# A change to a kernel

A Trainium2 kernel in raw Bass. Each change is traced through the code before it is run; then its result is given, and at the end why.

## The inputs

From the reference program:

~~~python
D_MODEL = 1024
BATCH = 1
SEQ = 1024
DEPTH = 2
GRID_W = 64
CTX_LEN = 256
RMS_EPS = 1e-6
DN_HEADS = 4
DN_DK = 128
DN_DV = 128
DN_CHUNK = 64
QKV_CONV = 3
SC_WIDTH = 512
SC_CONV = 3
DN_QK_W = DN_HEADS * DN_DK
DN_V_W = DN_HEADS * DN_DV
QKV_W = 2 * DN_QK_W + DN_V_W
C_GATE = QKV_W
C_ALPHA = C_GATE + DN_V_W
C_BETA = C_ALPHA + 2 * DN_HEADS
C_SC = C_BETA + 2 * DN_HEADS
IN0_COLS = C_SC + 3 * SC_WIDTH
MIX0_WIDTH = DN_V_W + SC_WIDTH
ATT_HEADS = 16
ATT_KV_HEADS = 4
GQA_GROUP = ATT_HEADS // ATT_KV_HEADS
ATT_HD = 64
WINDOW = 128
Q_BLOCK = 128
ROPE_BASE = 10000.0
IN1_COLS = (ATT_HEADS + 2 * ATT_KV_HEADS) * ATT_HD
MIX1_WIDTH = ATT_HEADS * ATT_HD
N_GROUPS = 4
EXPERTS_PER_GROUP = 8
N_EXPERTS = N_GROUPS * EXPERTS_PER_GROUP
TOP_K = 2
D_EXPERT = 512
MOE_BLOCK = 128
N_EVEN = (DEPTH + 1) // 2
N_ODD = DEPTH // 2
kernel_name = 'hybrid_deltanet_shortconv_swa_hmoe_prefix_dit'
F32 = jnp.float32
_drawn_inputs = setup_inputs
def setup_inputs(seed: int = 0) -> dict:
    key = jax.random.key(seed)
    ks = jax.random.split(key, 24)
    D = D_MODEL
    def nrm(k, shape, fan):
        return jax.random.normal(k, shape, F32) * (fan ** -0.5)
    def std(k, shape):
        return jax.random.normal(k, shape, F32)
    dt = jnp.exp(jax.random.uniform(ks[13], (N_EVEN, 2, DN_HEADS), F32,
                                    minval=math.log(1e-3), maxval=math.log(1e-1)))
    return {
        'x': std(ks[0], (BATCH, SEQ, D)),
        'c': std(ks[1], (BATCH, D)),
        'ctx': std(ks[2], (BATCH, CTX_LEN, D)),
        'c_ctx': std(ks[3], (D,)),
        'ada_w': nrm(ks[4], (DEPTH, D, 6 * D), D),
        'ada_b': 0.02 * std(ks[5], (DEPTH, 6 * D)),
        'norm_mix': 1.0 + 0.1 * std(ks[6], (DEPTH, D)),
        'norm_ffn': 1.0 + 0.1 * std(ks[7], (DEPTH, D)),
        'norm_final': 1.0 + 0.1 * std(ks[8], (D,)),
        'ab_w_in': nrm(ks[9], (N_EVEN, D, IN0_COLS), D),
        'ab_conv_qkv': nrm(ks[10], (N_EVEN, QKV_CONV, QKV_W), QKV_CONV),
        'ab_conv_sc': nrm(ks[11], (N_EVEN, SC_CONV, SC_WIDTH), SC_CONV),
        'ab_a_log': jnp.log(jax.random.uniform(ks[12], (N_EVEN, 2, DN_HEADS), F32, minval=1.0, maxval=16.0)),
        'ab_dt_bias': dt + jnp.log(-jnp.expm1(-dt)),
        'ab_out_norm': 1.0 + 0.1 * std(ks[14], (N_EVEN, DN_DV)),
        'ab_w_out': nrm(ks[15], (N_EVEN, MIX0_WIDTH, D), MIX0_WIDTH),
        'at_w_in': nrm(ks[16], (N_ODD, D, IN1_COLS), D),
        'at_sink': 0.5 * std(ks[17], (N_ODD, ATT_HEADS)),
        'at_w_out': nrm(ks[18], (N_ODD, MIX1_WIDTH, D), MIX1_WIDTH),
        'moe_w_group': nrm(ks[19], (DEPTH, D, N_GROUPS), D),
        'moe_w_expert': nrm(ks[20], (DEPTH, D, N_EXPERTS), D),
        'moe_w1': nrm(ks[21], (DEPTH, N_EXPERTS, D, D_EXPERT), D),
        'moe_w3': nrm(ks[22], (DEPTH, N_EXPERTS, D, D_EXPERT), D),
        'moe_w2': nrm(ks[23], (DEPTH, N_EXPERTS, D_EXPERT, D), D_EXPERT),
    }
def setup_inputs(seed=0):
    import zlib
    import numpy as np
    out = dict(_drawn_inputs(seed))
    spreads = {}
    factors = {'at_sink': 8.0}
    for name, (base, spread) in spreads.items():
        noise = np.random.default_rng([zlib.crc32(name.encode()), seed]).standard_normal(out[name].shape)
        drawn = base * np.exp(spread * noise) if base else spread * noise
        out[name] = jnp.asarray(drawn.astype(out[name].dtype))
    for name, factor in factors.items():
        out[name] = (out[name] * factor).astype(out[name].dtype)
    return out
~~~

## The kernel

This version passes the check below. Parts that the changes do not touch are left out, as marked.

~~~python
from contextlib import ExitStack, contextmanager
import numpy as np
import concourse.bass as bass
import concourse.mybir as mybir
F32 = mybir.dt.float32
I32 = mybir.dt.int32
U32 = mybir.dt.uint32
ACT = mybir.ActivationFunctionType
ALU = mybir.AluOpType
AX = mybir.AxisListType
P = 128
D = 1024
KC = D // P
SEQ, CTX = 1024, 256
TOK = SEQ + CTX
NT = TOK // P
CT = CTX // P
LT = SEQ // P
EPS = 1e-6
NH = 4
W0 = NH * P
ATT_H, ATT_KV, HD = 16, 4, 64
# ... lines 23 to 30 left out
UNIT = P // 2
MAXP = ((2 * TOK + NE * (UNIT - 1)) // UNIT + 1) // 2
# ... lines 33 to 35 left out
def primed(n):
    return n + PRIME
PADTOK = TOK + 4
LAT0 = CTX + 2
SPANS = ((0, CTX), (CTX, 512), (CTX + 512, 512))
class Steps:
    def __init__(self, eng, sem, per=0):
        self.eng, self.sem, self.per, self.base, self.n = eng, sem, per, 0, 0
# ... lines 44 to 64 left out
    def sb(self, name, shape, dt=F32):
        self.ids += 1
        return self.scopes[-1].enter_context(self.nc.sbuf_tensor(f"{name}_{self.ids}", list(shape), dt))
    def sem(self, name, start=PRIME):
        self.ids += 1
        sem = self.nc.alloc_semaphore(f"{name}_{self.ids}")
        self.sems[-1].append(sem)
        if start:
            self.unprimed.append(sem)
        return sem
    def block(self):
        for sem in self.unprimed:
# ... lines 77 to 80 left out
class Early:
    def __init__(self, k, name, order):
        self.src, self.order = k.dram[name][0].rearrange("(j p) n -> p j n", p=P), order
        self.w = k.sb(name, [P, KC, 512 * len(order)])
        self.w_in = k.sem(f"{name}_in")
        self.all_in = 16 * len(order)
    def load(self, sp):
        for g in self.order:
            at = slice(g * 512, (g + 1) * 512)
# ... lines 90 to 92 left out
def modulation(k, l, block=None, banks_free=None):
# ... lines 94 to 97 left out
    c = k.sb("c", [P, 2, KC])
    sc = k.sb("silu_c", [P, KC, 2])
    w = k.sb("ada_w", [P, KC, Q * NW])
    rows, bias, norms = k.sb("rows", [P, GR, NW]), k.sb("bias", [P, GR, NW]), k.sb("norms", [P, NW])
    c_in, c_silu, consts_in = k.sem("c_in", 0), k.sem("c_silu", 0), k.sem("consts_in", 0)
    w_in = [k.sem(f"ada_w_in{j}", 0) for j in range(KC)]
# ... lines 104 to 110 left out
    def _(sp):
# ... lines 112 to 114 left out
        for g in range(GR):
            for j in range(KC):
                if g:
                    sp.wait_ge(piece_used, (g - 1) * KC + j + 1)
                sp.dma_start(w[:, j, :], src[l, g, :, j, :]).then_inc(w_in[j], 16)
    if l == 0:
        @block.gpsimd
        def _(pool):
            pool.dma_start(k.eye[:], dr["const_eye"]).then_inc(h_in, 16)
            pool.dma_start(k.tri[:], dr["const_tri"].rearrange("d p n -> p d n")).then_inc(h_in, 16)
            pool.dma_start(k.H[:, 0:CT, :], dr["ctx"].rearrange("b (t p) d -> p (b t) d", p=P)).then_inc(h_in, 16)
            pool.dma_start(k.H[:, CT:NT, :], dr["x"].rearrange("b (t p) d -> p (b t) d", p=P)).then_inc(h_in, 16)
# ... lines 127 to 130 left out
    def _(pe):
        pe.wait_ge(c_silu, 1)
        for g in range(GR):
# ... lines 134 to 137 left out
            for j in range(KC):
                pe.wait_ge(w_in[j], (g + 1) * 16)
                for q in RQ:
                    mm = pe.matmul(bank(g, q)[32 * q:32 * q + 2, :], sc[:, j, :],
                                   w[:, j, q * NW:(q + 1) * NW], start=(j == 0), stop=(j == KC - 1))
                mm.then_inc(piece_used, 1)
# ... lines 144 to 161 left out
    def _(dve):
        dve.wait_ge(consts_in, 16 * 16)
        for g in range(GR):
            dve.wait_ge(piece_used, (g + 1) * KC)
            for q in RQ:
                on = slice(32 * q, 32 * q + 2)
                nc.vector.tensor_tensor(rows[on, g, :], bank(g, q)[on, :], bias[on, g, :], ALU.add).then_inc(run_taken, 1)
            for q in RQ:
                if (g, q) in scales:
                    on = slice(32 * q, 32 * q + 2)
# ... lines 172 to 175 left out
    row = k.dram["mods"][l, v:v + 1, m * D:(m + 1) * D]
    eng.dma_start(dst, row.to_broadcast([P, D])).then_inc(done, 16)
def norm_mod(k, l, which, first, aT=None, logits=None, early=None):
# ... lines 179 to 191 left out
    NL = GROUPS + NE
    if moe:
        wr = k.sb("w_route", [P, KC, NL])
        fT = k.sb("fT", [P, 2, KC, P])
# ... lines 196 to 222 left out
    def _(act):
        for n, t in enumerate(t for t in range(first, NT) if t % 3 != 2):
# ... lines 225 to 229 left out
        def body(i, n, v):
            for u in range(2):
# ... lines 232 to 234 left out
                for half in range(2):
# ... lines 236 to 238 left out
                    else:
                        dst = aT[:, 4 * half:4 * half + 4, ds(i * (2 * P) + u * P, P)]
                    nc.scalar.copy(dst, src).then_inc(aT_ready, 1)
            if moe:
                for u in range(2):
                    act.wait_ge(logits_ready, primed(2 + 2 * n + u + 1))
                    nc.scalar.copy(logits[:, ds(i * 2 + u - first, 1), :].rearrange("p a e -> p (a e)"),
                                   k.bank[4 + u][:, 0:NL]).then_inc(logits_taken, 1)
        passes(act, body)
    @block.vector
    def _(dve):
        mine = [t for t in range(first, NT) if t % 3 == 2]
        for n, t in enumerate(mine):
            if n:
                dve.wait_ge(dve_sums, primed(n))
            nc.vector.tensor_tensor_reduce(out=sq[:, 2, :], in0=H[:, t, :], in1=H[:, t, :], scale=1.0, scalar=0.0,
                                           op0=ALU.mult, op1=ALU.add, accum_out=rstd[:, t:t + 1]).then_inc(dve_sums, 1)
        dve.wait_ge(dve_sums, primed(len(mine)))
        dve.wait_ge(sumsq_ready, primed(NT - first - len(mine)))
        nc.vector.tensor_scalar(rstd[:, first:], rstd[:, first:], 1.0 / D, EPS, ALU.mult, ALU.add).then_inc(mean_ready, 1)
        dve.wait_ge(root_ready, primed(1))
        nc.vector.reciprocal(rstd[:, first:], rstd[:, first:]).then_inc(rstd_ready, 1)
        dve.wait_ge(rstd_ready, primed(1))
        dve.wait_ge(rows_in, primed(16 * (2 * len(vs) + 2 * moe)))
        st = Steps(dve, order, 2)
        def body(i, n, v):
            st.at(n)
            for u in range(2):
                r = rstd[:, ds(i * 2 + u, 1)]
                dve.wait_ge(a_turned, primed(2 + 2 * n + u - 1))
                if moe:
                    dve.wait_ge(a_stored[u], primed(n * 16))
                st.link(nc.vector.scalar_tensor_tensor(
                    out=a[u][:], in0=H[:, ds(i * 2 + u, 1), :].rearrange("p a d -> p (a d)"), scalar=r,
                    in1=A[:, v, :], op0=ALU.mult, op1=ALU.mult))
                nc.vector.tensor_tensor(a[u][:], a[u][:], S[:, v, :], ALU.add).then_inc(a_ready, 1)
            st.end()
        passes(dve, body)
    @block.tensor
    def _(pe):
        pe.sem_inc(a_turned, 2)
        if moe:
            pe.sem_inc(logits_ready, 2)
        def body(i, n, v):
            pe.wait_ge(aT_ready, primed(4 * n))
            for u in range(2):
                pe.wait_ge(a_ready, primed(2 * n + u + 1))
                for c in range(KC):
                    t = pe.transpose(k.bank[2 * u + c // 4][:, (c % 4) * P:(c % 4 + 1) * P],
                                     a[u][:, c * P:(c + 1) * P], k.eye[:])
                t.then_inc(a_turned, 1)
            if moe:
                pe.wait_ge(logits_taken, primed(2 * n))
                for u in range(2):
                    pe.wait_ge(aT_ready, primed(4 * n + 2 * u + 2))
                    for c in range(KC):
                        mm = pe.matmul(k.bank[4 + u][:, 0:NL], fT[:, u, c, :], wr[:, c, :],
                                       start=(c == 0), stop=(c == KC - 1))
                    mm.then_inc(logits_ready, 1)
        passes(pe, body)
def project0(k, aT):
    nc, dr = k.nc, k.dram
    PARTS = 7
    QC, ALPHA = 3 * W0, 4 * W0
    SC = ALPHA + 4 * NH
    COLS = (0, W0, 2 * W0, QC, SC + W0, SC + 2 * W0, SC)
    w = [k.sb(f"w{j}", [P, KC, P]) for j in range(PARTS)]
    wab = k.sb("w_ab", [P, KC, 4 * NH])
    cq = k.sb("conv_qkv", [P, 3, 3 * NH])
    csc = k.sb("conv_sc", [P, 3, NH])
    x = k.sb("x_raw", [P, PADTOK])
    y = k.sb("y", [P, PADTOK])
    z = k.sb("z", [P, PADTOK])
    bt = k.sb("by_token", [P, NT, P])
    ones, zero = k.sb("ones", [P, P]), k.sb("zero", [P, D])
    zero_set, cleared = k.sem("zero_set"), k.sem("cleared", 0)
    r = k.sb("inv_norm", [P, 2, 512])
    w_in = [k.sem(f"w_in{j}") for j in range(PARTS)]
    w_used = [k.sem(f"w_used{j}") for j in range(PARTS)]
    wab_in = k.sem("w_ab_in")
    consts_in, ones_set, pads_set = k.sem("consts_in"), k.sem("ones_set"), k.sem("pads_set")
# ... lines 320 to 326 stand in the diff
    bt_free = k.sem("bt_free")
    turn_taken, bt_stored = k.sem("turn_taken"), k.sem("bt_stored", 0)
    order, root_ready = k.sem("dve_order"), k.sem("root_ready")
# ... lines 330 to 335 stand in the diff
    @block.sync
    def _(sp):
        sp.dma_start(wab[:], dr["ab_w_in"][0, :, ALPHA:SC].rearrange("(j p) n -> p j n", p=P)).then_inc(wab_in, 16)
        src = dr["ab_w_in"][0].rearrange("(j p) n -> p j n", p=P)
        for j in range(PARTS):
            sp.dma_start(w[j][:], src[:, :, COLS[j]:COLS[j] + P]).then_inc(w_in[j], 16)
            if j == 1:
                for t in range(3):
                    sp.dma_start(cq[:, t, :], dr["ab_conv_qkv"][0, t].rearrange("(c p) -> p c", p=P),
                                 allow_slow_non_contiguous=True).then_inc(consts_in, 16)
                    sp.dma_start(csc[:, t, :], dr["ab_conv_sc"][0, t].rearrange("(c p) -> p c", p=P),
                                 allow_slow_non_contiguous=True).then_inc(consts_in, 16)
        with sp.Fori(1, NH) as h:
            for j in range(PARTS):
                sp.wait_ge(z_ready[j % 2], primed((h - 1) * CNT[j % 2] + use(j) + 1))
                sp.dma_start(w[j][:], src[:, :, ds(h * P + COLS[j], P)]).then_inc(w_in[j], 16)
    def store_channels(eng, part, h):
        out = dr["heads"][part]
        eng.dma_start(out[0:CT, :, ds(h * P, P)].rearrange("t p n -> p t n"),
                      z[:, 0:CTX].rearrange("p (t n) -> p t n", n=P)).then_inc(y_stored, 16)
        eng.dma_start(out[CT:NT, :, ds(h * P, P)].rearrange("t p n -> p t n"),
                      z[:, LAT0:LAT0 + SEQ].rearrange("p (t n) -> p t n", n=P)).then_inc(y_stored, 16)
    @block.gpsimd
    def _(pool):
        nc.gpsimd.memset(ones[:], 1.0).then_inc(ones_set, 1)
        nc.gpsimd.memset(zero[:], 0.0).then_inc(zero_set, 1)
        pool.wait_ge(zero_set, primed(1))
        more = dr["moe_y"][2 * NT * P:SLOTS, :].rearrange("(b p) d -> p b d", p=P)
        pool.dma_start(more, zero[:].unsqueeze(1).to_broadcast([P, MAXP - 2 * NT, D])).then_inc(cleared, 16)
        with pool.Fori(0, NH) as h:
            for n, part in enumerate((0, 1)):
                pool.wait_ge(y_ready, primed(h * 2 + n + 1))
                store_channels(pool, part, h)
            for n, part in enumerate((2, 3)):
                pool.wait_ge(turn_taken, primed(h * 6 + 3 * n + 3))
                pool.dma_start(dr["heads"][part, :, :, ds(h * P, P)].rearrange("t p n -> p t n"),
                               bt[:]).then_inc(bt_stored, 16)
                pool.wait_ge(bt_stored, h * 32 + 16 * n + 16)
                pool.sem_inc(bt_free, 1)
        pool.wait_ge(y_stored, NH * 64)
        pool.wait_ge(bt_stored, NH * 32)
        pool.wait_ge(cleared, 16)
    @block.tensor
# ... lines 379 to 387 stand in the diff
        def part(h, j):
            s = j % 2
            pe.wait_ge(w_in[j], primed((h + 1) * 16))
            pe.wait_ge(z_copied[s], primed(h * COPIED[s] + use(j)))
            pe.wait_ge(z_gated[s], primed(h))
            for n, (at, width) in enumerate(SPANS):
                for c in range(KC):
                    mm = pe.matmul(k.bank[3 * s + n][:, 0:width], w[j][:, c, :], aT[:, c, at:at + width],
                                   start=(c == 0), stop=(c == KC - 1))
            mm.then_inc(z_ready[s], 1)
        def aux(h, m):
            pe.wait_ge(norm_taken, primed(h * 6 + min(max(m - 1, 0), 6)))
            pe.wait_ge(turn_taken, primed(h * 6 + max(m - 7, 0)))
            return k.bank[6 + m % 2]
        def norms(h, n):
            pe.wait_ge(sq_ready, primed(h * 2 + n + 1))
            for s, (at, width) in enumerate(SPANS):
                at += 2 if s else 0
                pe.matmul(aux(h, 3 * n + s)[:, 0:width], ones[:], y[:, at:at + width],
                          start=True, stop=True).then_inc(norm_ready, 1)
        def turns(h, n):
            if n == 0:
                pe.wait_ge(y_ready, primed(h * 2 + 2))
            else:
                pe.wait_ge(silu_ready, primed(h * 3 + 3))
            for g in range(3):
                to = aux(h, 6 + 3 * n + g)
                for q in range(min(4, NT - 4 * g)):
                    t = 4 * g + q
                    at = t * P + (2 if t >= CT else 0)
                    mm = pe.transpose(to[:, q * P:(q + 1) * P], z[:, at:at + P], k.eye[:])
                mm.then_inc(norm_ready, 1)
        with pe.Fori(0, NH) as h:
            part(h, 0)
            part(h, 1)
            norms(h, 0)
            part(h, 2)
            norms(h, 1)
            part(h, 3)
            turns(h, 0)
            part(h, 4)
# ... lines 429 to 438 stand in the diff
            act.wait_ge(z_ready[s], primed(h * CNT[s] + use(j) + 1))
            for n, (at, width) in enumerate(SPANS):
                at += 3 if n else 1
                c = nc.scalar.copy(dst[:, at:at + width], k.bank[3 * s + n][:, 0:width])
            c.then_inc(z_copied[s], 1)
        def silu(h, n):
            act.wait_ge(conv_ready, primed(h * 4 + n + 1))
            nc.scalar.activation(z[:, 0:PADTOK - 2], y[:, 0:PADTOK - 2], ACT.Silu).then_inc(silu_ready, 1)
        def square(h, n):
            act.wait_ge(silu_ready, primed(h * 3 + n + 1))
            nc.scalar.activation(y[:, 0:PADTOK - 2], z[:, 0:PADTOK - 2], ACT.Square).then_inc(sq_ready, 1)
            for s, (_, width) in enumerate(SPANS):
                m = 3 * n + s
                act.wait_ge(norm_taken, primed(h * 6 + m + 1))
                nc.scalar.activation(r[:, m % 2, 0:width], r[:, m % 2, 0:width], ACT.Sqrt).then_inc(root_ready, 1)
        def take_turns(h, n):
            act.wait_ge(bt_free, primed(h * 2 + n))
            for g in range(3):
                act.wait_ge(norm_ready, primed(h * AUX + 6 + 3 * n + g + 1))
                tiles = min(4, NT - 4 * g)
                nc.scalar.copy(bt[:, 4 * g:4 * g + tiles, :].rearrange("p t n -> p (t n)"),
                               k.bank[6 + g % 2 if n == 0 else 7 - g % 2][:, 0:tiles * P]).then_inc(turn_taken, 1)
        with act.Fori(0, NH) as h:
            raw(h, 0, x)
            act.wait_ge(z_gated[1], primed(h))
            silu(h, 0)
            square(h, 0)
            act.wait_ge(conv_ready, primed(h * 4 + 1))
            raw(h, 1, x)
            act.wait_ge(y_stored, h * 64 + 32)
            silu(h, 1)
            square(h, 1)
            raw(h, 2, x)
            act.wait_ge(z_ready[1], primed(h * CNT[1] + use(3) + 1))
            for m, (at, width) in enumerate(SPANS):
                c = nc.scalar.activation(k.gate[:, ds(h, 1), at:at + width].rearrange("p a n -> p (a n)"),
                                         k.bank[3 + m][:, 0:width], ACT.Silu)
            c.then_inc(z_copied[1], 1)
            take_turns(h, 0)
            act.wait_ge(y_stored, h * 64 + 64)
# ... lines 479 to 484 stand in the diff
            m = nc.vector.memset(x[:, at:at + (2 if at == CTX + 1 else 1)], 0.0)
        m.then_inc(pads_set, 1)
        dve.wait_ge(consts_in, primed(16 * 6))
        st = Steps(dve, order, 4 * 2 + 2 * 5)
        N = PADTOK - 2
        def conv(h, taps, col):
            c = taps[:, :, ds(h + col, 1)].rearrange("p t a -> p (t a)")
            st.link(nc.vector.tensor_scalar(y[:, 0:N], x[:, 0:N], c[:, 0:1], None, ALU.mult))
            st.link(nc.vector.scalar_tensor_tensor(out=y[:, 0:N], in0=x[:, 1:N + 1], scalar=c[:, 1:2],
                                                   in1=y[:, 0:N], op0=ALU.mult, op1=ALU.add))
            nc.vector.scalar_tensor_tensor(out=y[:, 0:N], in0=x[:, 2:N + 2], scalar=c[:, 2:3],
                                           in1=y[:, 0:N], op0=ALU.mult, op1=ALU.add).then_inc(conv_ready, 1)
        def normalise(h, n, scale):
            for s, (at, width) in enumerate(SPANS):
                at += 2 if s else 0
                m = 3 * n + s
                dve.wait_ge(norm_ready, primed(h * AUX + m + 1))
                nc.vector.tensor_scalar(r[:, m % 2, 0:width], k.bank[6 + m % 2][:, 0:width], EPS, None,
                                        ALU.add).then_inc(norm_taken, 1)
                dve.wait_ge(root_ready, primed(h * 6 + m + 1))
                st.link(nc.vector.reciprocal(r[:, m % 2, 0:width], r[:, m % 2, 0:width]))
                c = nc.vector.scalar_tensor_tensor(out=z[:, at:at + width], in0=z[:, at:at + width],
                                                   scalar=scale, in1=r[:, m % 2, 0:width], op0=ALU.mult, op1=ALU.mult)
                if s < 2:
                    st.link(c)
            c.then_inc(y_ready, 1)
        with dve.Fori(0, NH) as h:
            st.at(h)
            dve.wait_ge(z_copied[0], primed(h * 3 + 1))
            conv(h, cq, 0)
            normalise(h, 0, P ** -0.5)
            dve.wait_ge(z_copied[1], primed(h * 2 + 1))
            conv(h, cq, NH)
            normalise(h, 1, 1.0)
            dve.wait_ge(z_copied[0], primed(h * 3 + 2))
            conv(h, cq, 2 * NH)
            dve.wait_ge(z_copied[0], primed(h * 3 + 3))
            dve.wait_ge(z_ready[1], primed(h * CNT[1] + 3))
            for n, (at, width) in enumerate(SPANS):
                at += 3 if n else 1
                c = nc.vector.tensor_tensor(x[:, at:at + width], z[:, at:at + width],
                                            k.bank[3 + n][:, 0:width], ALU.mult)
            c.then_inc(z_gated[1], 1)
            dve.wait_ge(z_gated[1], primed(h + 1))
            dve.wait_ge(silu_ready, primed(h * 3 + 3))
            conv(h, csc, 0)
            dve.wait_ge(conv_ready, primed(h * 4 + 4))
            dve.wait_ge(z_ready[0], primed(h * CNT[0] + 4))
            for n, (at, width) in enumerate(SPANS):
                c = nc.vector.tensor_tensor(k.short[:, ds(h, 1), at:at + width].rearrange("p a n -> p (a n)"),
                                            y[:, at + (2 if n else 0):at + (2 if n else 0) + width],
                                            k.bank[n][:, 0:width], ALU.mult)
            c.then_inc(z_gated[0], 1)
            st.end()
def delta_scan(k, oT):
    nc, dr = k.nc, k.dram
    R2 = range(2)
    merge = k.sb("merge", [P, 2, LEVELS, P])
    ones = k.sb("ones", [P, P])
    alog = k.sb("a_log", [P, 2 * NH])
    dtb = k.sb("dt_bias", [P, 2 * NH])
    ST = [P, NT, 2 * NH]
    la, beta, g, tot = k.sb("log_a", ST), k.sb("beta", ST), k.sb("g", ST), k.sb("g_total", ST)
    beg, kdec, egl, tmp = k.sb("beta_eg", ST), k.sb("k_decay", ST), k.sb("eg_total", ST), k.sb("tmp", ST)
    def per_dir(name):
        return [k.sb(f"{name}{d}", [P, NH, P]) for d in R2]
    def per_step(name):
        return [[k.sb(f"{name}{d}{u}", [P, NH, P]) for u in R2] for d in R2]
    KT, QT, K, V = per_step("KT"), per_step("QT"), per_step("K"), per_dir("V")
    GU, BI, Dc, EG = per_dir("g_rows_in"), per_dir("b_rows_in"), per_dir("decay"), per_dir("eg_rows")
    Dm, AT, KQ = per_dir("decay_masked"), per_dir("AT"), per_dir("KQ")
    DB = k.sb("decay_beta", [P, NH, P])
    T, TT, Pm, QTd = per_dir("T"), per_dir("TT"), per_dir("A_T_off"), per_dir("QT_decayed")
    VB, R, VN, VD, S = per_dir("V_beta"), per_dir("R"), per_dir("v_new"), per_dir("v_decayed"), per_dir("S")
    consts_in, ones_set, state_set, stats = k.sem("consts_in"), k.sem("ones_set"), k.sem("state_set"), k.sem("stats")
    prep_act, prep_pe, prep_order = k.sem("prep_act"), k.sem("prep_pe"), k.sem("prep_order")
    def sems(name):
        return [k.sem(f"{name}{d}") for d in R2]
    tile_in, rows_in = [[k.sem(f"tile_in{d}{u}") for u in R2] for d in R2], sems("rows_in")
    v_in = sems("v_in")
# ... lines 565 to 572 left out
    bank = [[k.bank[4 * d + n][:].rearrange("p (h n) -> p h n", h=NH) for n in range(4)] for d in R2]
    flat = [[k.bank[4 * d + n] for n in range(4)] for d in R2]
    block = k.block()
    assert CT == 2
    def passes(eng, body):
        for s in range(CT):
            body(s, 0, s, (s, CT - 1 - s))
        with eng.Fori(1, NT // 2) as i:
            for u in R2:
                s = eng.snap(i * 2 + u, min_val=CT, max_val=NT - 1)
                body(s, i, u, (s, eng.snap(i * -2 + (NT + CT - 1 - u), min_val=CT, max_val=NT - 1)))
# ... lines 584 to 591 left out
    def _(sp):
# ... lines 593 to 595 left out
        def body(s, i, u, tiles):
            for d in R2:
# ... lines 598 to 600 left out
                for part, dst in enumerate((QT, KT, K)):
# ... lines 602 to 609 left out
    def _(pool):
# ... lines 611 to 615 left out
        def body(s, i, u, tiles):
            for d in R2:
                pool.wait_ge(g_rows[d], primed(s))
                nc.gpsimd.tensor_tensor(GU[d][:], all_heads(k.tri[:, d, :]), stat(la, tiles[d], d), ALU.mult).then_inc(rows_in[d], 1)
                nc.gpsimd.tensor_tensor(BI[d][:], all_heads(k.eye[:]), stat(beta, tiles[d], d), ALU.mult).then_inc(rows_in[d], 1)
# ... lines 621 to 624 left out
            for d in R2:
# ... lines 626 to 629 left out
                nc.gpsimd.tensor_tensor(TT[d][:], all_heads(k.eye[:]), TT[d][:], ALU.subtract).then_inc(tt0_ready[d], 1)
# ... lines 631 to 643 left out
    def _(act):
# ... lines 645 to 650 left out
        nc.scalar.activation(beta[:], k.ab[:, :, 2 * NH:], ACT.Sigmoid).then_inc(prep_act, 1)
# ... lines 652 to 657 left out
        def body(s, i, u, tiles):
# ... lines 659 to 665 left out
            for d in R2:
                act.wait_ge(vn_ready[d], primed(s + 1))
                act.wait_ge(o_ready[d], primed(s))
                nc.scalar.copy(VN[d][:], bank[d][1]).then_inc(vn_copied[d], 1)
        passes(act, body)
    @block.vector
    def _(dve):
# ... lines 673 to 675 left out
        prep.link(nc.vector.tensor_tensor(la[:], k.ab[:, :, 0:2 * NH], bias, ALU.add))
# ... lines 677 to 694 left out
        def body(s, i, u, tiles):
# ... lines 696 to 709 left out
            for d in R2:
                dve.wait_ge(a_turned[d], primed(s + 1))
                st.link(nc.vector.tensor_tensor(T[d][:], bank[d][0], all_heads(merge[:, d, 0, :]), ALU.mult))
                nc.vector.tensor_tensor(T[d][:], all_heads(k.eye[:]), T[d][:], ALU.subtract).then_inc(t_ready[d], 1)
# ... lines 714 to 749 left out
    def _(pe):
# ... lines 751 to 758 left out
        def heads(to, lhs, rhs, start=True, stop=True):
            for h in range(NH):
                mm = pe.matmul(to[:, h, :], lhs[:, h, :], rhs[:, h, :], start=start, stop=stop)
            return mm
        def body(s, i, u, tiles):
# ... lines 764 to 777 left out
            for d in R2:
                pe.wait_ge(at_ready[d], primed(s + 1))
                pe.wait_ge(eg_ready[d], primed(s + 1))
                for h in range(NH):
                    mm = pe.transpose(bank[d][0][:, h, :], AT[d][:, h, :], k.eye[:])
                mm.then_inc(a_turned[d], 1)
# ... lines 784 to 805 left out
            for d in R2:
                pe.wait_ge(vn_copied[d], primed(s + 1))
                pe.wait_ge(qtd_ready[d], primed(s + 1))
                for h in range(NH):
                    pe.matmul(bank[d][2][:, h, :], S[d][:, h, :], QTd[d][:, h, :], start=True, stop=False)
                    mm = pe.matmul(bank[d][2][:, h, :], VN[d][:, h, :], KQ[d][:, h, :], start=False, stop=True)
                mm.then_inc(o_ready[d], 1)
# ... lines 813 to 816 left out
def gate_heads(k, oT, early):
# ... lines 818 to 824 left out
    def span(x, h, at, width):
        return x[:, ds(h, 1), at:at + width].rearrange("p a n -> p (a n)")
# ... lines 827 to 831 left out
    def _(pool):
        nc.gpsimd.memset(ones[:], 1.0).then_inc(ones_set, 1)
        with pool.Fori(0, NH) as h:
            for n, (at, width) in enumerate(SPANS):
                pool.wait_ge(normed, primed(h * 3 + n + 1))
                o = span(oT, h, at, width)
                nc.gpsimd.tensor_tensor(o, o, span(k.gate, h, at, width), ALU.mult).then_inc(gated, 1)
    @block.scalar
    def _(act):
        with act.Fori(0, NH) as h:
            for n, (at, width) in enumerate(SPANS):
                act.wait_ge(sum_ready, primed(h * 3))
                nc.scalar.activation(sq[:, n, 0:width], span(oT, h, at, width), ACT.Square).then_inc(sq_ready, 1)
            for n, (at, width) in enumerate(SPANS):
                act.wait_ge(mean_ready, primed(h * 3 + n + 1))
                nc.scalar.activation(r[:, n, 0:width], r[:, n, 0:width], ACT.Sqrt).then_inc(root_ready, 1)
    @block.tensor
    def _(pe):
        pe.wait_ge(ones_set, primed(1))
        with pe.Fori(0, NH) as h:
            for n, (at, width) in enumerate(SPANS):
                pe.wait_ge(sq_ready, primed(h * 3 + n + 1))
                pe.wait_ge(mean_ready, primed(h * 3))
                pe.matmul(k.bank[n][:, 0:width], ones[:], sq[:, n, 0:width], start=True, stop=True).then_inc(sum_ready, 1)
    @block.vector
    def _(dve):
        dve.wait_ge(w_in, primed(16))
        st = Steps(dve, order, 3)
        with dve.Fori(0, NH) as h:
            st.at(h)
            for n, (at, width) in enumerate(SPANS):
                dve.wait_ge(sum_ready, primed(h * 3 + n + 1))
                dve.wait_ge(normed, primed(h * 3))
                nc.vector.tensor_scalar(r[:, n, 0:width], k.bank[n][:, 0:width], 1.0 / P, EPS, ALU.mult,
                                        ALU.add).then_inc(mean_ready, 1)
            for n, (at, width) in enumerate(SPANS):
                dve.wait_ge(root_ready, primed(h * 3 + n + 1))
                st.link(nc.vector.reciprocal(r[:, n, 0:width], r[:, n, 0:width]))
                o = span(oT, h, at, width)
                nc.vector.scalar_tensor_tensor(out=o, in0=o, scalar=wn[:], in1=r[:, n, 0:width],
                                               op0=ALU.mult, op1=ALU.mult).then_inc(normed, 1)
            st.end()
def project_out(k, l, first, lhs, weights):
# ... lines 875 to 879 left out
    tiles = range(first, NT)
# ... lines 881 to 885 left out
    def _(pe):
        pe.wait_ge(w_in, primed(weights.all_in))
        for n, t in enumerate(tiles):
            if n >= 2:
                pe.wait_ge(y_scaled, primed(2 * n - 2))
            for half in range(2):
                for c in range(KC):
                    mm = pe.matmul(k.bank[2 * (n % 2) + half][:], lhs(c, t), w[:, c, half * 512:(half + 1) * 512],
                                   start=(c == 0), stop=(c == KC - 1))
                mm.then_inc(y_ready, 1)
    @block.vector
    def _(dve):
        dve.wait_ge(g_in, primed(32))
        for n, t in enumerate(tiles):
            if n >= 2:
                dve.wait_ge(h_added, primed(n - 1))
            for half in range(2):
                dve.wait_ge(y_ready, primed(2 * n + half + 1))
                nc.vector.tensor_tensor(y[:, n % 2, half * 512:(half + 1) * 512], k.bank[2 * (n % 2) + half][:],
                                        g[:, 0 if t < CT else 1, half * 512:(half + 1) * 512],
                                        ALU.mult).then_inc(y_scaled, 1)
    @block.gpsimd
    def _(pool):
        for n, t in enumerate(tiles):
# ... lines 910 to 919 left out
def route(k, first, logits, slots, wts, table):
# ... lines 921 to 933 left out
    MOST = TOK // UNIT
# ... lines 935 to 955 left out
    def _(pool):
        nc.gpsimd.memset(ones[:], 1.0).then_inc(consts, 1)
        nc.gpsimd.tensor_tensor(strict[:], k.tri[:, 0, :], k.eye[:], ALU.subtract).then_inc(consts, 1)
# ... lines 959 to 983 left out
    def _(dve):
# ... lines 985 to 1046 left out
        R = slice(0, NE)
# ... lines 1048 to 1077 left out
        per = tf[:, Table.OF_BLOCK:].rearrange("p (b n) -> p b n", n=Table.PER)
# ... lines 1079 to 1102 left out
def experts(k, l, first, table):
# ... lines 1104 to 1106 left out
    w13 = k.sb("w13", [P, RING, 2, KC * FF])
    w2 = k.sb("w2", [P, RING, FC * D])
    idx, one = k.sb("idx", [P, MAXP + 1], I32), k.sb("idx_block", [P, 1], I32)
    x, xT = k.sb("x", [P, D]), k.sb("xT", [P, KC, P])
# ... lines 1111 to 1128 left out
    def _(sp):
        def entry(base, m, lo, hi):
            return sp.value_load(table[0:1, ds(m + base, 1)], min_val=lo, max_val=hi)
        def load13(m, r, wait=True):
            e = entry(Table.EXPERT, m, 0, NE - 1)
            used = entry(Table.BLOCKS_UPTO, m - RING, 1, MAXP) if wait else None
            for half, name in enumerate(("moe_w1", "moe_w3")):
# ... lines 1136 to 1167 left out
    X, UP, HT, Y = (0, 1), (2, 3), 4, (5, 6)
    @block.tensor
    def _(pe):
# ... lines 1171 to 1176 left out
        def turn_x(j):
# ... lines 1178 to 1181 left out
            for c in range(KC):
                t = pe.transpose(k.bank[X[c // 4]][:, (c % 4) * P:(c % 4 + 1) * P], x[:, c:D:KC], k.eye[:])
            t.then_inc(x_turned, 1)
        def turn_h(j):
            pe.wait_ge(h_ready, primed(j + 1))
            for c in range(FC):
                t = pe.transpose(k.bank[HT][:, c * P:(c + 1) * P], h[:, c:FF:FC], k.eye[:])
# ... lines 1189 to 1191 left out
        def up(j, buf, loads):
# ... lines 1193 to 1196 left out
            def products(r):
                for half in R2:
                    for c in range(KC):
                        for u in R2:
                            mm = pe.matmul(k.bank[UP[half]][u * UNIT:(u + 1) * UNIT, :], xT[:, c, u * UNIT:(u + 1) * UNIT],
                                           w13[:, r if u else ds(buf[0], 1), half, c * FF:(c + 1) * FF].rearrange(
                                               "p n -> p n" if u else "p a n -> p (a n)"),
                                           start=(c == 0), stop=(c == KC - 1))
                    mm.then_inc((xw1_ready, up_ready)[half], 1)
            by_buffer(buf[1], products)
        def down(j):
# ... lines 1208 to 1213 left out
            def products(r):
                for half in R2:
                    for c in range(FC):
                        for u in R2:
                            at = c * D + half * 512
                            mm = pe.matmul(k.bank[Y[half]][u * UNIT:(u + 1) * UNIT, :], hT[:, c, u * UNIT:(u + 1) * UNIT],
# ... lines 1220 to 1222 left out
                    mm.then_inc((y0_mm, y_mm)[half], 1)
# ... lines 1224 to 1239 left out
    def _(act):
# ... lines 1241 to 1246 left out
        def turned(j):
# ... lines 1248 to 1250 left out
            nc.scalar.copy(*copy_xT(0)).then_inc(xT_act, 1)
        def second(j):
            act.wait_ge(y_mm, primed(j + 1))
            act.wait_ge(y_stored, primed(j * 16))
            nc.scalar.copy(y[:, 512:], k.bank[Y[1]][:]).then_inc(y_act, 1)
# ... lines 1256 to 1316 left out
def combine(k, l, first, slots, wts, final=False):
# ... lines 1318 to 1367 left out
    def _(dve):
# ... lines 1369 to 1373 left out
        for n in range(T):
# ... lines 1375 to 1377 left out
            nc.vector.tensor_tensor(y[:, n, 1, :], y[:, n, 1, :], g[:, 0 if first + n < CT else 1, :],
# ... lines 1379 to 1407 left out
def project1(k, aT, weights):
# ... lines 1409 to 1425 left out
    def rounds(t):
        return t if t < CT else CT + 3 * (t - CT)
    def stores(t):
        return sum(48 if x >= CT else 32 for x in range(t % 2, t, 2))
    def place(t):
        return t - CT + 1 if t >= CT else LT + 2 + t
    @block.sync
    def _(sp):
# ... lines 1434 to 1436 left out
        for at in (0, LT + 1):
            sp.dma_start(dr["att_k"][at], pad[:]).then_inc(padded, 16)
            sp.dma_start(dr["att_v"][at], pad[:, 0:KW]).then_inc(padded, 16)
        for t in range(NT):
            s = t % 2
            sp.wait_ge(taken, primed(rounds(t + 1)))
            if t >= CT:
                sp.dma_start(dr["att_q"][t - CT], out[s][:, 0:8, :].rearrange("p c n -> p (c n)")).then_inc(stored[s], 16)
# ... lines 1445 to 1450 left out
    def _(pe):
        pe.wait_ge(w_in, primed(weights.all_in))
        def project(t):
# ... lines 1454 to 1456 left out
            for g in ((2,) if t < CT else (0, 1, 2)):
                for c in range(KC):
                    mm = pe.matmul(k.bank[3 * s + g][:], aT[:, c, t * P:(t + 1) * P], w[:, c, g * 512:(g + 1) * 512],
                                   start=(c == 0), stop=(c == KC - 1))
            mm.then_inc(z_ready, 1)
        def turn(t):
            s = t % 2
            pe.wait_ge(kd_ready, primed(t + 1))
            for g in ((2,) if t < CT else (0, 1, 2)):
                r = rounds(t) + (g if t >= CT else 0)
                if r >= 2:
                    pe.wait_ge(taken, primed(r - 1))
                for q in range(4):
# ... lines 1470 to 1472 left out
                    mm = pe.transpose(k.bank[6 + r % 2][:, q * P:(q + 1) * P], src, k.eye[:])
                mm.then_inc(turned, 1)
# ... lines 1475 to 1480 left out
    def _(act):
        for t in range(NT + 1):
            if t < NT:
# ... lines 1484 to 1487 left out
                for g in ((2,) if t < CT else (0, 1, 2)):
                    c = nc.scalar.copy(z[s][:, g * 512:(g + 1) * 512], k.bank[3 * s + g][:])
                c.then_inc(z_copied, 1)
                if t < CT:
                    act.wait_ge(z_copied, primed(t + 1))
                    keys = z[s][:, QW:QW + KW].rearrange("p (h d) -> p h d", h=ATT_KV)
                else:
                    act.wait_ge(first_ready, primed(t - CT + 1))
                    act.wait_ge(second_ready, primed(t - CT + 1))
# ... lines 1497 to 1499 left out
                nc.scalar.copy(kd[s][:], keys.unsqueeze(2).to_broadcast([P, ATT_KV, 2, HD])).then_inc(kd_ready, 1)
            if t > 0:
                u = t - 1
                for g in ((2,) if u < CT else (0, 1, 2)):
                    r = rounds(u) + (g if u >= CT else 0)
                    act.wait_ge(turned, primed(r + 1))
                    nc.scalar.copy(out[u % 2][:, 4 * g:4 * g + 4, :].rearrange("p c n -> p (c n)"),
                                   k.bank[6 + r % 2][:]).then_inc(taken, 1)
    def halves(t):
        s = t % 2
        u = z[s][:, 0:QW + KW].rearrange("p (h a b f) -> p h a b f", a=2, b=2, f=NF)
        cos, sin = (rope[:, t - CT, n].unsqueeze(1).to_broadcast([P, RH, 2, NF]) for n in R2)
        return u[:, :, :, 0, :], u[:, :, :, 1, :], cos, sin
    @block.vector
    def _(dve):
        dve.wait_ge(rope_in, primed(16))
        st = Steps(dve, dve_order)
        for t in range(CT, NT):
# ... lines 1518 to 1524 left out
    def _(pool):
# ... lines 1526 to 1528 left out
        for t in range(CT, NT):
# ... lines 1530 to 1535 left out
def attend(k, att, early):
# ... lines 1537 to 1545 left out
    kc, vc = k.sb("k_ctx", [P, KVS, C]), k.sb("v_ctx", [P, CT, KVS * HD])
# ... lines 1547 to 1578 left out
    def _(sp):
        for t in range(CT):
# ... lines 1581 to 1596 left out
    def _(pe):
        pe.wait_ge(ctx_in, primed(64))
        pe.wait_ge(ones_set, primed(1))
        def scores(n, m):
# ... lines 1601 to 1605 left out
            rows = [slice(HD * h, HD * h + HD) for h in R2]
# ... lines 1607 to 1611 left out
        def turn(n, m):
            for r in range(3):
                f = fill(m, r)
                wait_fill(pe, n, f)
                for h in ((r,) if r < 2 else R2):
                    pe.wait_ge(p_ready, primed(n * M + m + 1))
                    for c in (range(4) if r < 2 else (4,)):
                        at = c * P if r < 2 else h * P
                        mm = pe.transpose(k.bank[6 + f % 2][:, at:at + P], pr[m % 2][:, h, c * P:(c + 1) * P], k.eye[:])
                mm.then_inc(turned, 1)
        def output(n, m):
# ... lines 1623 to 1627 left out
            for h in R2:
                mm = pe.matmul(k.bank[6 + f % 2][HD * h:HD * h + HD, 0:2 * P], ones[:], dg[g % 2][:, h, :, :], start=True, stop=True)
            mm.then_inc(r_ready, 1)
# ... lines 1631 to 1635 left out
            for c in range(5):
                for h in R2:
                    v = vw[u][:, c, kv * HD:(kv + 1) * HD] if c < 3 else vc[:, c - 3, kv * HD:(kv + 1) * HD]
                    mm = pe.matmul(to[HD * h:HD * h + HD, 0:2 * P], v, pt[g % 2][:, c, h, :, :],
                                   start=(c == 0), stop=(c == 4))
            mm.then_inc(o_ready, 1)
# ... lines 1642 to 1651 left out
    def _(act):
# ... lines 1653 to 1666 left out
        with act.Fori(0, PASSES) as n:
            exponentials(n, 0)
            for m in range(M):
                if m + 1 < M:
                    exponentials(n, m + 1)
                for h in R2:
# ... lines 1673 to 1676 left out
                    nc.scalar.copy(pt[g % 2][:, 0:4, h, m % 2, :],
                                   k.bank[6 + fill(m, h) % 2][:].rearrange("p (c n) -> p c n", c=4)).then_inc(pt_act, 1)
                if m % 2:
                    act.wait_ge(r_ready, primed(n * KM + g + 1))
                    act.wait_ge(o_taken, primed(n * KM + g - 1 if g >= 2 else n * KM))
                    nc.scalar.copy(rb[g % 2][:], k.bank[6 + fill(m, 3) % 2][:, 0:2 * P].rearrange("p (c n) -> p c n", c=2)).then_inc(r_copied, 1)
    @block.gpsimd
    def _(pool):
        nc.gpsimd.memset(ones[:], 1.0).then_inc(ones_set, 1)
        with pool.Fori(0, PASSES) as n:
            for m in range(M):
# ... lines 1688 to 1691 left out
                nc.gpsimd.tensor_tensor(dg[g % 2][:, :, m % 2, :], k.eye[:].unsqueeze(1).to_broadcast([P, 2, P]),
                                        small[m % 2]["den"][:].unsqueeze(2).to_broadcast([P, 2, P]), ALU.mult).then_inc(diag_ready, 1)
    @block.vector
    def _(dve):
# ... lines 1696 to 1700 left out
        def maxima(n, m):
# ... lines 1702 to 1705 left out
            heads = slice(2 * (m % PAIRS), 2 * (m % PAIRS) + 2)
# ... lines 1707 to 1746 left out
def constants():
# ... lines 1748 to 1750 left out
    for n in range(LEVELS):
        pair = (i[:, None] >> (n + 1)) == (i[None, :] >> (n + 1))
        for d, low in enumerate((i[:, None] > i[None, :], i[:, None] < i[None, :])):
# ... lines 1754 to 1762 left out
    return {
        "const_eye": np.eye(P, dtype=np.float32),
# ... lines 1765 to 1770 left out
def build(nc, dram):
    k = Kernel(nc, dram)
    with k.scope():
        k.bank = [k.scopes[-1].enter_context(nc.psum_tensor(f"bank{b}", [P, 512], F32)) for b in range(8)]
        k.H = k.sb("H", [P, NT, D])
        k.eye = k.sb("eye", [P, P])
# ... lines 1777 to 1779 left out
        with k.scope():
            k.gate = k.sb("gate", [P, NH, TOK])
            k.short = k.sb("short", [P, NH, TOK])
            k.ab = k.sb("ab", [P, NT, 4 * NH])
            with k.scope():
                aT = k.sb("aT", [P, KC, TOK])
                with k.scope():
                    norm_mod(k, 0, 0, 0, aT=aT)
                with k.scope():
                    project0(k, aT)
            with k.scope():
                oT = k.sb("oT", [P, NH, TOK])
# ... lines 1792 to 1800 left out
        with k.scope():
            aT = k.sb("aT", [P, KC, TOK])
            w_in = Early(k, "at_w_in", (2, 0, 1))
            with k.scope():
                norm_mod(k, 1, 0, 0, aT=aT, early=w_in)
            with k.scope():
                project1(k, aT, w_in)
        with k.scope():
            att = k.sb("att", [P, KC, SEQ])
# ... lines 1810 to 1812 left out
            with k.scope():
                project_out(k, 1, CT, lambda c, t: att[:, c, (t - CT) * P:(t - CT + 1) * P], w_out)
        moe(k, 1, CT)
# ... lines 1816 to 1818 left out
def kernel(**inputs):
# ... lines 1820 to 1826 left out
    for name, shape, dt in (
        ("mods", (2, 2, MODS * D), F32),
        ("heads", (4, NT, P, W0), F32),
        ("moe_x", (TOK, D), F32),
# ... lines 1831 to 1841 left out
~~~

## The check

Each version is built for the chip and then run in the instruction-level simulator with its race detector on. The run must end, and the outputs must be finite and agree with the reference within bounds. A version can fail by a data race, a semaphore race, a deadlock, NaN or inf, wrong values, a read of memory that it has not written, or a refusal by the build. The simulator fills memory that was never written with NaN and refuses most reads of bytes that still belong to an earlier tile.

## Change 1, to the kernel above

~~~diff
--- before.py
+++ after.py
@@ -320,7 +320,8 @@
     z_ready = [k.sem(f"z_ready{s}") for s in range(2)]
     z_copied = [k.sem(f"z_copied{s}") for s in range(2)]
     z_gated = [k.sem(f"z_gated{s}") for s in range(2)]
-    ab_ready, ab_taken = k.sem("ab_ready"), k.sem("ab_taken")
+    ab_ready, ab_taken, ab_turned = k.sem("ab_ready"), k.sem("ab_taken"), k.sem("ab_turned")
+    abT = k.sb("abT", [P, 512])
     conv_ready, silu_ready = k.sem("conv_ready"), k.sem("silu_ready")
     sq_ready, norm_ready, norm_taken = k.sem("sq_ready"), k.sem("norm_ready"), k.sem("norm_taken")
     y_ready, y_stored = k.sem("y_ready"), k.sem("y_stored", 0)
@@ -330,6 +331,8 @@
     block = k.block()
     def use(j):
         return j // 2
+    def ab_rows(n):
+        return slice(32 * n, 32 * n + 4 * NH)
     CNT = (4, 3)
     COPIED = (3, 2)
     AUX = 12
@@ -379,9 +382,9 @@
     def _(pe):
         pe.wait_ge(wab_in, primed(16))
         pe.wait_ge(ones_set, primed(1))
-        for t in range(NT):
-            for j in range(KC):
-                mm = pe.matmul(k.bank[7][:, t * 4 * NH:(t + 1) * 4 * NH], aT[:, j, t * P:(t + 1) * P], wab[:, j, :],
+        for j in range(KC):
+            for n, (at, width) in enumerate(SPANS):
+                mm = pe.matmul(k.bank[7][ab_rows(n), 0:width], wab[:, j, :], aT[:, j, at:at + width],
                                start=(j == 0), stop=(j == KC - 1))
         mm.then_inc(ab_ready, 1)
         pe.wait_ge(ab_taken, primed(1))
@@ -429,10 +432,18 @@
             turns(h, 1)
             part(h, 5)
             part(h, 6)
+        pe.wait_ge(turn_taken, primed(NH * 6))
+        for t in range(NT):
+            n, at = (0, t * P) if t < CT else (1 + (t - CT) // 4, (t - CT) % 4 * P)
+            mm = pe.transpose(k.bank[6][:, t * 4 * NH:(t + 1) * 4 * NH], abT[ab_rows(n), at:at + P],
+                              k.eye[ab_rows(n), ab_rows(n)])
+        mm.then_inc(ab_turned, 1)
     @block.scalar
     def _(act):
         act.wait_ge(ab_ready, primed(1))
-        nc.scalar.copy(k.ab[:].rearrange("p t n -> p (t n)"), k.bank[7][:, 0:NT * 4 * NH]).then_inc(ab_taken, 1)
+        for n, (at, width) in enumerate(SPANS):
+            c = nc.scalar.copy(abT[ab_rows(n), 0:width], k.bank[7][ab_rows(n), 0:width])
+        c.then_inc(ab_taken, 1)
         act.wait_ge(pads_set, primed(1))
         def raw(h, j, dst):
             s = j % 2
@@ -479,6 +490,8 @@
             silu(h, 2)
             take_turns(h, 1)
             raw(h, 4, z)
+        act.wait_ge(ab_turned, primed(1))
+        nc.scalar.copy(k.ab[:].rearrange("p t n -> p (t n)"), k.bank[6][:, 0:NT * 4 * NH])
     @block.vector
     def _(dve):
         for at in (0, CTX + 1, PADTOK - 1):
~~~

### Trace

1. The diff, hunk by hunk.
 - Names: semaphore `ab_turned` is added, and SBUF tile `abT` [128, 512] fp32.
 - Helper `ab_rows(n)`: partitions 32n to 32n+15.
 - PE head: ten token-tile groups into bank 7 become three groups, `wab` stationary and `aT` spans moving, at rows 0, 32 and 64 of bank 7.
 - PE tail, after the head loop: a wait on `turn_taken`, ten transposes of `abT` into bank 6, then `ab_turned`.
 - ACT head: three copies from bank 7 to `abT`, with `ab_taken` on the last.
 - ACT tail: a wait on `ab_turned`, then a copy of bank 6 to `k.ab`.

2. Space. `abT` adds 2048 bytes per partition. The named tiles live here are H and aT (40960 each), gate and short (20480 each), ab 640, eye 512, tri 1024, w 28672, wab 512, cq and csc 192, x, y, z 15408, bt 5120, ones 512, zero 4096, r 4096. That is 183664, or 185712 with `abT`. Usable space is about 212992, so the margin is far above 5 KiB.

3. PE head shapes. `wab[:, j, :]` is [128, 16] and `aT[:, j, at:at + width]` is [128, 256] or [128, 512], so the output is [16, width] at most 512 fp32, one bank. `SPANS` gives (0,256), (256,512), (768,512). Output starts 0, 32, 64 are legal column tiles.

4. Are three accumulation groups open at once in bank 7 destructive? At j=0 the starts fire for n=0, 1, 2, and each clears bits. The Trainium skill's PSUM page says the clear covers the bank times the quadrants written, and that groups in different quadrants of one bank are independent. The quadrants are 0, 1 and 2, so n=1's start leaves n=0's bits alone. For j=1..7 each adds onto its own rows. All three use K=128, so there is one row tile with differing column tiles, which may share a bank. This closes.

5. Handover of bank 7. `mm` at the end is j=7, n=2, and PE matmuls complete in program order, so `ab_ready` covers all 24. ACT waits `ab_ready, primed(1)`, then copies rows 0..15 columns 0:256, rows 32..47 and rows 64..79 columns 0:512. ACT is a strict FIFO, and `c.then_inc(ab_taken, 1)` is on the third copy. PE's unchanged `pe.wait_ge(ab_taken, primed(1))` stands before any later use of bank 7. The copies read only rows that matmuls wrote, and the same wait covers PE's later read of `abT`.

6. Tail indices by hand. t=0: n=0, at=0. t=1: n=0, at=128. t=2: n=1, at=0. t=5: n=1, at=384. t=6: n=2, at=0. t=9: n=2, at=384. Each [16, 128] source was written: row group 0 has columns 0:256 only and is read to 255. The identity `k.eye[ab_rows(n), ab_rows(n)]` is the 16 by 16 diagonal block on the same partitions as the source. The output is [128, 16] at columns 16t, up to 160. Token order and the 16 columns match the old layout of `k.ab`, so the values would be right if every write lands.

7. Is bank 6 free at the tail? `aux` for m=6..11 uses bank 6 at m=6, 8, 10, and the last of those is read by `take_turns`. ACT raises `turn_taken` six times per head, so 24 over four heads, and PE waits `primed(NH * 6)`. DVE's reads of bank 6 were at m ≤ 5, and `aux` at m ≥ 7 already waited `norm_taken` at h*6+6. No other engine remains in bank 6.

8. Does the tail deadlock? ACT's last `take_turns(3, 1)` needs norm_ready 3*12+12, which PE has raised in `turns(3, 1)`. After it, ACT's `raw(h, 4, z)` waits on `z_ready[0]` from `part(h, 4)`, or the later use of that slot; those PE parts come before the tail. PE then gets its 24th increment and ACT gets `ab_turned`. There is no cycle. Apart from the priming increment, `ab_turned` has one incrementing instruction and one wait.

9. What orders the ten transposes among themselves? Their contraction is over 16 partitions: t=0, 1 start at partition 0, t=2..5 at partition 32, t=6..9 at partition 64. The row tile comes from where the operands start in SBUF, so these are row tiles 0, 32 and 64, each occupying one 32-row strip. Every one writes partitions 0..127 of the same `k.bank[6]`.

10. Does queue order on TensorE suffice? The skill's TensorE page states that matmuls start and complete in program order, yet tiles in distinct row groups run concurrently, with starts about 4 ns apart, and that an LDWEIGHTS to a non-conflicting row group is pulled ahead. So t=2 can stream while t=1 is still writing, and t=6 while t=5 is. The PSUM page says different row tiles cannot access the same PSUM bank at the same time, that software must synchronise them, and that two such writes of one tiling mode into one bank × quadrant raise the collision. Between t=1 and t=2 the loop has no wait, and the only increment is after t=9. Nothing printed closes this.

11. Could the head's wait or the differing columns separate them? The wait on `turn_taken` stands before t=0 only. Columns 16..31 (t=1) and 32..47 (t=2) are disjoint, but the bank and all four quadrants are shared. Each output has 16 fp32 columns, above the four at which the error was measured. The old head used K=128 for all its products, so it had one row tile; this hazard is new with the tail.

12. The ACT tail. The copy of bank 6 to `k.ab` follows `ab_turned`, raised on the last transpose. It carries no increment, and `k.ab` is read in `delta_scan`, a later block. The last `k.short` write likewise has an increment that no printed wait in this block consumes for h=3, so completion at the end of a block rests on the block itself, whose lines are not printed. No evidence of a fault comes from here.

13. Weighing. Space, shapes, values, semaphores and the bank 7 groups all hold. The one open finding is in bank 6: the transitions t=1 to t=2 and t=5 to t=6 put two row tiles into one bank with nothing between them. A check that tracks PSUM conflicts between row tiles would report it when the tail runs. If it only follows engine order, the values come out right. The forecast is a PSUM bank conflict among PE's own writes.

Verdict before the run: it fails with a data race (chance of passing: 36 in 100).

### Result

The version failed with a data race.

~~~text
PsumBankConflict: PSUM bank conflict (core 0): PE WRITE(bank6) and the earlier PE WRITE(bank6) both use PSUM bank 6, partitions 0-31, and nothing orders them: the earlier instruction is PE instruction #978 and engine PE is only synchronized with PE instructions through #928. PSUM collision: two Tensor Engine matmuls from different row tiles (stationary operands at SBUF partitions 0 and 32, tiling mode 32x128) write the same PSUM bank quadrant (partitions 0-127 and 0-127) without ordering. The PE array runs different row tiles of one tiling mode concurrently; on trn2 this is NRT error 1004 (PSUM_COLLISION) at 4 or more fp32 columns per matmul and silently wrong sums at 1-2 columns.
Prior Instruction I-1070 :  PE Matmult out=[dt.float32@bank6_set+16:[[512, 128], [1, 16]]] in=[dt.float32@eye_2_set:[[128, 16], [1, 16]], dt.float32@abT_94_set+128:[[512, 16], [1, 128]]] start_tensor_calc=True stop_tensor_calc=True is_transpose=True tile_size=(32, 128) tile_position=(0, 0) 
Current Instruction I-1071 :  PE Matmult out=[dt.float32@bank6_set+32:[[512, 128], [1, 16]]] in=[dt.float32@eye_2_set+4128:[[128, 16], [1, 16]], dt.float32@abT_94_set+16384:[[512, 16], [1, 128]]] start_tensor_calc=True stop_tensor_calc=True is_transpose=True tile_size=(32, 128) tile_position=(32, 0) 
~~~

## Trying a fix

Steps 9 to 11 found this fault: I-1070 is t=1 at partition 0, I-1071 is t=2 at partition 32, both in bank 6, unordered. A repair that keeps these row tiles in bank 6 needs each earlier row tile complete, at t=6 too; self-waits on `ab_turned` supply that without spending another bank.

~~~diff
--- before.py
+++ after.py
@@ -436,7 +436,7 @@
         for t in range(NT):
             n, at = (0, t * P) if t < CT else (1 + (t - CT) // 4, (t - CT) % 4 * P)
-            mm = pe.transpose(k.bank[6][:, t * 4 * NH:(t + 1) * 4 * NH], abT[ab_rows(n), at:at + P],
-                              k.eye[ab_rows(n), ab_rows(n)])
-        mm.then_inc(ab_turned, 1)
+            pe.wait_ge(ab_turned, primed(t))
+            pe.transpose(k.bank[6][:, t * 4 * NH:(t + 1) * 4 * NH], abT[ab_rows(n), at:at + P],
+                         k.eye[ab_rows(n), ab_rows(n)]).then_inc(ab_turned, 1)
     @block.scalar
     def _(act):
@@ -491,5 +491,5 @@
             take_turns(h, 1)
             raw(h, 4, z)
-        act.wait_ge(ab_turned, primed(1))
+        act.wait_ge(ab_turned, primed(NT))
         nc.scalar.copy(k.ab[:].rearrange("p t n -> p (t n)"), k.bank[6][:, 0:NT * 4 * NH])
     @block.vector
~~~

Each transpose starts only after the completion increment of the one before, so both row tile changes, t=2 and t=6, are ordered. The count reaches `primed(NT)`, which ACT now awaits before reading bank 6; each later PE increment follows the PE wait that does not count it. No space is added. The remaining risk is a fault the stop hid: the last ACT copy to `k.ab` has no increment and relies on the end of the block. Chance of passing: 88 in 100.

The patched version passed the check.

The run shows that the version passes the check when every transpose waits for the one before it; the patched version was not run on a chip. The patch cures the fault but adds more order than needed: only the waits at t=2 and t=6 separate row tiles. The seven at t=1, 3 to 5 and 7 to 9 order transposes of one row tile, for which queue order suffices, and the one at t=0 has no earlier transpose to wait for. A version with the waits at t=2 and t=6 alone was not run.

## Why change 1 failed

The deciding rule is on the Trainium skill's PSUM page: two TensorE writes from different row tiles of one tiling mode into one bank × quadrant must be ordered by software; here disjoint columns did not help. Before the change, the head products for `k.ab` used K=128, so all had one row tile and queue order sufficed. A chip would be harmed too: at 16 columns the page and the message both give error 1004 (not run).

The trace in hindsight. The forecast was right. Step 10 decided it, on the row tiles found in step 9, and named t=1 to t=2, the very pair reported.
Step 2's sum holds: its listed terms add to 183664, or 185712 with `abT`, so space was not the problem.
Step 13's "If it only follows engine order" is settled: the checker follows row tiles.
Step 4's claim for bank 7, one row tile with three column tiles, is supported: the patched version keeps those matmuls and passes.
Step 12 leans on left-out lines for the unsignalled copy to `k.ab`; the patched version keeps that copy and passes.

To carry over. When a change makes PE matmuls or transposes of one tiling mode read operands from different 32-partition starts, check whether two of them write one PSUM bank in a shared quadrant with nothing that makes the later wait until the earlier has completed; TensorE queue order does not separate row tiles of one tiling mode.
